# A change to a kernel

A Trainium2 kernel in raw Bass. Each change is traced through the code before it is run; then its result is given, and at the end why.

## The inputs

From the reference program:

~~~python
D_MODEL = 1024
BATCH = 1
SEQ = 256
DEPTH = 2
BRANCH_W = D_MODEL // 2
N_BRANCH = 3
SB_HDIM = 64
SB_HEADS = BRANCH_W // SB_HDIM
SB_QBLOCK = 128
MB_HDIM = 64
MB_HEADS = BRANCH_W // MB_HDIM
MB_BLOCK = 256
MB_TOPK = 3
MB_QCHUNK = 16
ROPE_THETA = 500000.0
ROPE_DIM = MB_HDIM // 4
ML_HEADS = 4
ML_HDIM = BRANCH_W // ML_HEADS
ML_CHUNK = 64
CONV_W = 4
N_GROUPS = 4
EXPERTS_PER_GROUP = 8
N_EXPERTS = N_GROUPS * EXPERTS_PER_GROUP
EXPERT_TOPK = 2
D_EXPERT = D_MODEL // 4
RMS_EPS = 1e-6
P_IN = 10 * BRANCH_W + 2 * ML_HEADS + N_BRANCH * D_MODEL
kernel_name = "hybrid_sb_moba_mlstm_hmoe"
_drawn_inputs = setup_inputs
def setup_inputs(seed: int = 0) -> dict:
    key = jax.random.key(seed)
    ks = jax.random.split(key, 20)
    def nrm(k, shape, scale):
        return jax.random.normal(k, shape, jnp.float32) * scale
    x = nrm(ks[0], (BATCH, SEQ, D_MODEL), 1.0)
    start = jax.random.randint(ks[1], (BATCH,), 0, 4096, dtype=jnp.int32)
    positions = (start[:, None] + jnp.arange(SEQ, dtype=jnp.int32)[None, :]).astype(jnp.int32)
    norm1_g = 1.0 + nrm(ks[2], (DEPTH, D_MODEL), 0.02)
    w_in = nrm(ks[3], (DEPTH, D_MODEL, P_IN), D_MODEL ** -0.5)
    qn_g = 1.0 + nrm(ks[4], (DEPTH, MB_HDIM), 0.02)
    kn_g = 1.0 + nrm(ks[5], (DEPTH, MB_HDIM), 0.02)
    conv_w = nrm(ks[6], (DEPTH, CONV_W, 2 * BRANCH_W), CONV_W ** -0.5)
    i_bias = nrm(ks[7], (DEPTH, ML_HEADS), 0.1)
    f_bias = jnp.linspace(3.0, 6.0, ML_HEADS, dtype=jnp.float32)[None, :] + nrm(ks[8], (DEPTH, ML_HEADS), 0.1)
    ml_gate_b = jnp.concatenate([i_bias, f_bias], axis=-1)
    w_branch = nrm(ks[9], (DEPTH, N_BRANCH, BRANCH_W, D_MODEL), BRANCH_W ** -0.5)
    w_out = nrm(ks[10], (DEPTH, D_MODEL, D_MODEL), D_MODEL ** -0.5)
    norm2_g = 1.0 + nrm(ks[11], (DEPTH, D_MODEL), 0.02)
    w_rg = nrm(ks[12], (DEPTH, D_MODEL, N_GROUPS), D_MODEL ** -0.5)
    b_rg = nrm(ks[13], (DEPTH, N_GROUPS), 0.01)
    w_re = nrm(ks[14], (DEPTH, D_MODEL, N_EXPERTS), D_MODEL ** -0.5)
    b_re = nrm(ks[15], (DEPTH, N_EXPERTS), 0.01)
    w1 = nrm(ks[16], (DEPTH, N_EXPERTS, D_MODEL, D_EXPERT), D_MODEL ** -0.5)
    w3 = nrm(ks[17], (DEPTH, N_EXPERTS, D_MODEL, D_EXPERT), D_MODEL ** -0.5)
    w2 = nrm(ks[18], (DEPTH, N_EXPERTS, D_EXPERT, D_MODEL), D_EXPERT ** -0.5)
    return {"x": x, "positions": positions, "norm1_g": norm1_g, "w_in": w_in,
            "qn_g": qn_g, "kn_g": kn_g, "conv_w": conv_w, "ml_gate_b": ml_gate_b,
            "w_branch": w_branch, "w_out": w_out, "norm2_g": norm2_g,
            "w_rg": w_rg, "b_rg": b_rg, "w_re": w_re, "b_re": b_re,
            "w1": w1, "w3": w3, "w2": w2}
def setup_inputs(seed=0):
    import zlib
    import numpy as np
    out = dict(_drawn_inputs(seed))
    spreads = {}
    factors = {'qn_g': 3.537, 'kn_g': 6.375, 'b_rg': 8.0, 'b_re': 6.714}
    for name, (base, spread) in spreads.items():
        noise = np.random.default_rng([zlib.crc32(name.encode()), seed]).standard_normal(out[name].shape)
        drawn = base * np.exp(spread * noise) if base else spread * noise
        out[name] = jnp.asarray(drawn.astype(out[name].dtype))
    for name, factor in factors.items():
        out[name] = (out[name] * factor).astype(out[name].dtype)
    return out
~~~

## The kernel

This version passes the check below. Parts that the changes do not touch are left out, as marked.

~~~python
from contextlib import ExitStack
import numpy as np
import concourse.bass as bass
from concourse import mybir
ALU = mybir.AluOpType
ACT = mybir.ActivationFunctionType
AX = mybir.AxisListType
F32 = mybir.dt.float32
F32R = mybir.dt.float32r
BF16 = mybir.dt.bfloat16
I32 = mybir.dt.int32
P = 128
SEQ, D = 256, 1024
DEPTH = 2
NT = SEQ // P
NK = D // P
W = D // 2
NC = W // P
HD = 64
HEADS = W // HD
ML_HEADS = 4
# ... lines 22 to 26 left out
NG, NE, FE = 4, 32, D // 4
NR = NG + NE
EPG = NE // NG
CHUNK = 512
COL_IF = 10 * W
COL_GATE = COL_IF + 2 * ML_HEADS
SLOTS = 32
MAX_ROUNDS = SEQ // SLOTS
BATCH = 8
HALF = BATCH // 2
BATCHES = NE // BATCH
PAIRS = NE // 2
# ... lines 39 to 48 stand in the diff
INDEX = {name: i for i, (name, _) in enumerate(CHUNKS)}
BIG = [(n, c) for n, c in CHUNKS if n != "if"]
STREAM = [("in", c) for _, c in BIG] + [("branch", b) for b in range(3)] + [("out", n) for n in range(2)]
PLACE = {n: i for i, (n, _) in enumerate(BIG)}
FIRST_BRANCH, FIRST_OUT = len(BIG), len(BIG) + 3
MIX_UNITS, MIX_PARTS = 2 * len(STREAM), PARTS * len(STREAM)
# ... lines 55 to 60 left out
class Chain:
    def __init__(self, eng, sem):
        self.eng, self.sem, self.n = eng, sem, 0
    def mark(self, ins):
        self.n += 1
        ins.then_inc(self.sem, 1)
        return self.n
    def until(self, n):
        self.eng.wait_ge(self.sem, n)
    def after(self, ins):
        self.until(self.mark(ins))
# ... lines 72 to 80 left out
        engines = (nc.sync, nc.scalar, nc.vector, nc.gpsimd, nc.tensor)
# ... lines 82 to 85 left out
class Region:
    def __init__(self, nc, at, end):
        self.nc, self.at, self.end = nc, at, end
    def sb(self, name, shape, dt=F32):
        tile = self.nc.alloc_sbuf_tensor_at(name, shape, dt, offset=self.at)
        self.at += -(-int(np.prod(shape[1:])) * (2 if dt == BF16 else 4) // 32) * 32
        assert self.at <= self.end, (name, self.at, self.end)
        return tile
    def part(self, size):
        self.at += size
        assert self.at <= self.end, (self.at, self.end)
        return Region(self.nc, self.at - size, self.at)
    def again(self):
        return Region(self.nc, self.at, self.end)
def tensors(nc, ctx):
# ... lines 101 to 104 left out
    end = nc.sbuf_usable_end // 32 * 32
    ctx.enter_context(nc.sbuf_tensor("arena", [P, (end - base) // 4], F32))
    whole = Region(nc, base, end)
    sb = whole.sb
    t.x = sb("x_res", [P, NT, D])
    t.ident, t.trineg, t.tri = (sb(n, [P, P]) for n in ("ident", "trineg", "tri"))
    t.neg_mask, t.ones, t.negones = (sb(n, [P, P]) for n in ("neg_mask", "ones", "negones"))
    t.eps, t.junk = sb("eps", [P, 1]), sb("junk", [P, 1])
    t.fold, t.index, t.index_i = sb("fold", [P, SLOTS]), sb("index", [P, NE]), sb("index_i", [P, NE], I32)
    t.slot_no = sb("slot_no", [P, SLOTS])
    t.in_group, t.in_group_i = sb("index_in_group", [P, NE]), sb("index_in_group_i", [P, NE], I32)
    t.pos_i, t.pos, t.freq = sb("pos_i", [P, NT], I32), sb("pos", [P, NT]), sb("freq", [P, ROT])
# ... lines 117 to 128 stand in the diff
    one = whole.part(36960)
    sb = one.again().sb
# ... lines 131 to 137 left out
    sb = one_b.sb
    units_one = sb("units_over_attention", [P, 4, UNIT])
    t.act1, t.u = sb("silu_h1", [P, 2, SLOTS]), sb("h3_weighted", [P, 2, SLOTS])
    t.lg = sb("logits", [P, NT, NR])
# ... lines 142 to 147 left out
    t.A = sb("assigned", [P, NT, NE], BF16)
    t.most = sb("most_tokens", [P, 2])
# ... lines 150 to 152 left out
    branches = r.sb("branchT_parts", [P, 3, 2, NC, SEQ], F32R)
    t.brT = [branches[:, :, part] for part in range(2)]
    gates_at = r.at
# ... lines 156 to 161 stand in the diff
    once_XT1 = r.again().sb("unit_over_XT1", [P, UNIT])
    XT1 = r.sb("XT1", [P, NK, BATCH * SLOTS])
    t.wif, t.ifT = r.again().sb("w_if", [P, NK, SLOTS]), Region(nc, r.at + 1024, two.end).sb("if_by_feature", [P, SEQ])
    units_gate = r.sb("unit_over_gates", [P, UNIT])
    t.xs = r.again().sb("scaled_x", [P, NT, D])
    once_y = r.again().sb("unit_over_y", [P, UNIT])
    t.yhi, t.ylo = r.sb("y_hi", [P, D], F32R), r.sb("y_lo", [P, D], F32R)
    spare = r.again()
    xn_first.append(r.sb("xn_first_lo", [P, D], F32R))
# ... lines 171 to 177 stand in the diff
    t.ring_a_at = [10, 11, 6, 8]
    three = whole.again()
    sb = three.again().sb
    t.ta, t.tb, t.tw = sb("attn_a", [P, 4, 384]), sb("attn_b", [P, 4, 384]), sb("attn_w", [P, 4, 384])
    t.convw, t.convr = sb("conv_w", [P, 4 * 2 * NC]), sb("conv_rows", [4 * 2 * NC, P])
    sb = spare.sb
# ... lines 184 to 191 left out
    r = three.again()
# ... lines 193 to 200 stand in the diff
    t.ps_a = ctx.enter_context(nc.psum_tensor("ps_a", [P, 4, 512], F32))
# ... lines 202 to 222 left out
    pos_in, sq_done, rs_ready, ach = (ph.sem(n) for n in ("positions_loaded", "sum_sq_done", "rstd_ready", "act_chain"))
# ... lines 224 to 284 left out
    ch, v = chain, nc.vector
# ... lines 286 to 291 left out
    big = float(1.5 * 2 ** 23)
# ... lines 293 to 295 left out
        ch.after(v.scalar_tensor_tensor(out=t.ang[:, :, :], in0=t.turn[:, :, :], scalar=-c,
                                        in1=t.ang[:, :, :], op0=ALU.mult, op1=ALU.add))
    ch.after(v.tensor_scalar(t.turn[:, :, :], t.ang[:, :, :], np.pi / 2, -two_pi, ALU.is_gt, ALU.mult))
    ch.after(v.scalar_tensor_tensor(out=t.turn[:, :, :], in0=t.ang[:, :, :], scalar=np.pi / 2,
                                    in1=t.turn[:, :, :], op0=ALU.add, op1=ALU.add))
# ... lines 301 to 303 left out
def layer(nc, t, d, l):
    ph = Phase(nc, f"l{l}")
    S = ph.sem
    last_layer = l == DEPTH - 1
# ... lines 308 to 320 left out
    hi_ready, lo_ready, part_used = S("high_ready"), S("low_ready"), S("part_used")
# ... lines 322 to 335 left out
    ml_s, ml_p, ml_pt, ml_w, ml_o, ml_e, sig = (S(n) for n in (
        "ml_scores", "ml_probs", "ml_probsT", "ml_probsT_copied", "ml_out", "ml_out_ready", "gates_ready"))
    merged, xm_added, ml_prod = S("merged"), S("x_mixed"), S("ml_product")
# ... lines 339 to 349 stand in the diff
    unit_in = [S(f"unit_in{i}") for i in range(len(t.once) + len(t.ring))]
    unit_used, y_first = S("unit_used"), S("y_first_half")
    sel_ready, selw_ready = S("select_ready"), S("weighted_ready")
    rows_given, rows_act, rows_dve = S("first_rows_given"), S("first_rows_act"), S("first_rows_dve")
# ... lines 354 to 357 left out
    esq_done, esum_ready, next_rs = S("next_sum_sq"), S("next_sum_sq_both"), S("next_rstd")
# ... lines 359 to 361 left out
    of_a_round = [unit_used, y_first, sel_ready, selw_ready, rows_given, rows_act, rows_dve, first_given, first_taken,
                  given, taken, h_copied, silu_h, hid_ready, yhi_done, ylo_done, s_done, s_last, x_added, round_over,
# ... lines 364 to 370 stand in the diff
    order, used, steps = [], [], []
# ... lines 372 to 387 left out
    def use_bank(p):
        nonlocal banks, gathers
        n = p // HALF
        i = gathers - n * len(STEPS)
        if n + 1 < BATCHES and i < len(STEPS):
            steps.append(("gather", (n + 1, i, banks)))
            banks += 1
            gathers += 1
    for p in range(PAIRS):
# ... lines 397 to 399 left out
        else:
            use_bank(p)
            outputs(p - 1)
# ... lines 403 to 432 stand in the diff
        @block.sync
        def _(sp):
            def after_branch(b):
                sp.wait_ge(part_used, PARTS * (FIRST_BRANCH + b + 1))
            def split_last(u):
                sp.wait_ge(lo_ready, 2 * (u + 1))
# ... lines 439 to 479 stand in the diff
                    for src, dst in [
# ... lines 481 to 485 left out
                        sp.dma_start(dst, src).then_inc(smalls, 16)
# ... lines 487 to 489 left out
                if u == MIX_RING + 16:
                    sp.dma_start(t.g2T[:, :], d.norm2_g[l].rearrange("(k p) -> p k", p=P),
                                 allow_slow_non_contiguous=True).then_inc(router_in, 16)
                    for src, dst in [
# ... lines 494 to 498 left out
                        sp.dma_start(dst, src).then_inc(router_in, 16)
                sp.wait_ge(lo_ready, 2 * (u - MIX_RING + 1))
                mixer_unit(sp, t, d, l, u, slot_in[u % MIX_RING])
                units_ahead(u)
# ... lines 503 to 511 stand in the diff
                        sp.sem_clear(s)
# ... lines 513 to 516 left out
            if not last_layer:
                load_gain1(sp, t, d, l + 1)
                for u in range(MIX_RING):
                    sp.wait_ge(unit_used, max(c for n, c in enumerate(used) if place_of(n) == ONCE + t.ring_a_at[u]))
# ... lines 521 to 529 left out
        def _(pool):
# ... lines 531 to 541 left out
        def _(pe):
# ... lines 543 to 549 left out
            def part(i):
                pe.wait_ge(hi_ready, i + 1)
                pe.wait_ge(lo_ready, i + 1)
                return mix_buf(whi, i), mix_buf(wlo, i)
# ... lines 554 to 691 left out
            def ml_out():
                pe.wait_ge(ml_w, 1)
                pe.wait_ge(proj_copied, INDEX["mlv"] + 1)
                for c in range(NC):
                    mm(psA[:, c, 0:256], mlv[:, 0, c * P:(c + 1) * P], tw[:, c, 0:256], start=True, stop=False,
                       skip_group_check=True)
# ... lines 698 to 709 left out
            def branch(b, halves=(0, 1)):
                pe.wait_ge(*((sb_e, 2), (mb_e, 2), (ml_e, 1))[b])
                for half in halves:
                    pair = take_pair()
# ... lines 714 to 721 stand in the diff
            project("if")
# ... lines 723 to 729 left out
            pair = take_pair()
            for q in range(PARTS):
# ... lines 732 to 758 stand in the diff
                    for tt in range(NT):
                        o = (k % 2) * SEQ + tt * P
# ... lines 761 to 781 stand in the diff
            mm(counts[:, NE:2 * NE], t.ones_bf[:, :], t.A[:, 0, :], start=False, stop=True,
               skip_group_check=True).then_inc(counted, 1)
# ... lines 784 to 789 stand in the diff
                        last = mm(dst, part[tt][:, k * P:(k + 1) * P], t.sel[:, tt, :, 0, :],
                                  start=tt == 0 and part is t.xn_hi, stop=tt == NT - 1 and part is t.xn_lo)
                return last
# ... lines 793 to 797 left out
            def select_T(bank, q):
                for j in range(2):
                    for tt in range(NT):
                        o = j * SEQ + tt * P
                        e = 2 * (2 * q + j)
# ... lines 803 to 821 stand in the diff
                    arrived(pe, n + w)
                    unit = unit_buf(n + w).rearrange("p (k n) -> p k n", k=NK)
                    for i in range(2):
                        for c in range(TILES):
                            ins = mm(ps_h[c * SLOTS:(c + 1) * SLOTS, w * FE:(w + 1) * FE], xT[:, 2 * c + i, slots],
                                     unit[:, 2 * c + i, :], start=w == 0 and i == 0, stop=i == 1,
                                     skip_group_check=True)
                            if i == 1:
                                ins.then_inc(unit_used, 1)
# ... lines 831 to 846 left out
            with pe.Fori(0, rounds) as r:
# ... lines 848 to 902 left out
                with pe.If(r + 1 < rounds):
                    pe.wait_ge(s_last, 4)
                    pe.sem_inc(round_over, 1)
# ... lines 906 to 911 stand in the diff
            A = nc.scalar.activation
            splits = [0]
            def split(count):
                for _ in range(count):
# ... lines 916 to 924 left out
                    if i >= SPLITS:
                        act.wait_ge(part_used, i - SPLITS + 1)
                    A(mix_buf(whi, i), mix_raw(i), ACT.Copy).then_inc(hi_ready, 1)
            def x_high(b):
                act.wait_ge(t.gain_in, 16 * (l + 1))
                act.wait_ge(xT_done, b + 1)
                for k in (2 * b, 2 * b + 1):
                    A(aT[0][:, k, :], psA[:, b, (k % 2) * SEQ:(k % 2 + 1) * SEQ], ACT.Copy,
                      scale=t.gain1[:, k:k + 1]).then_inc(xhi, 1)
# ... lines 934 to 1039 left out
            A(brT[0][:, 2], tb[:, :, 0:256], ACT.Copy).then_inc(out_hi, 1)
            split(2); sigmoid(NC + 2 * NK, NC + 3 * NK, "g5")
            nc.scalar.preload_act_table_set(EXP_LN)
            for half in range(2):
                split(2)
                act.wait_ge(merged, 5 + half)
                A(aT[0][:, 4 * half:4 * half + 4, :], gates[:, NC + 4 * half:NC + 4 * half + 4, :],
                  ACT.Copy).then_inc(merged_hi, 1)
            split(8)
            def rstd(tt, summed, done):
                act.wait_ge(summed, tt + 1)
# ... lines 1051 to 1092 stand in the diff
                        ins.then_inc(rows_act, 1)
            first_rows()
            act.wait_ge(rounds_ready, 1)
            rounds = act.value_load(t.rounds[0:1, 0:1], min_val=1, max_val=MAX_ROUNDS)
            with act.Fori(0, rounds) as r:
                for what, arg in steps:
                    if what == "hidden":
                        e, n = arg
                        act.wait_ge(unit_used, used[n + 1])
                        if e:
                            act.wait_ge(given, h_used[e - 1])
                        A(t.h[:, :], ps_h, ACT.Copy).then_inc(h_copied, 1)
                    elif what == "first":
                        kind, q = STEPS[arg]
                        bank = psP[:, arg - NK, :]
# ... lines 1108 to 1115 stand in the diff
                        kind, k = STEPS[i]
                        buf = n % 2
# ... lines 1118 to 1126 left out
                    elif what == "hT":
# ... lines 1128 to 1130 left out
                            act.wait_ge(hid_ready, e)
                        A(t.act1[:, :, :], ps_x[:, 0:2 * SLOTS].rearrange("p (j s) -> p j s", j=2),
# ... lines 1133 to 1140 stand in the diff
                                act.wait_ge(s_done, 2 * (p - 1) + n2 + 1)
                            A(t.yhi[:, n2 * 512:(n2 + 1) * 512], ps_y[:, n2, :], ACT.Copy).then_inc(yhi_done, 1)
                with act.If(r + 1 < rounds):
                    act.wait_ge(x_added, 4)
                    act.sem_inc(round_over, 1)
                    act.wait_ge(go_act, 1)
# ... lines 1147 to 1156 stand in the diff
        def _(dve):
# ... lines 1158 to 1160 left out
            def split(count):
                for _ in range(count):
# ... lines 1163 to 1167 left out
                    v.tensor_tensor(mix_buf(wlo, i), mix_raw(i), mix_buf(whi, i).bitcast(F32),
                                    ALU.subtract).then_inc(lo_ready, 1)
# ... lines 1170 to 1296 left out
            def merge(b, half):
# ... lines 1298 to 1304 left out
                ins = v.tensor_tensor(gb, ps, gb, ALU.mult)
                if b:
                    ch.after(ins)
                    ins = v.tensor_tensor(g0, g0, gb, ALU.add)
# ... lines 1309 to 1326 left out
            v.tensor_tensor(tb[:, :, 0:256], psA[:, :, 0:256], gates[:, 0:NC, :], ALU.mult).then_inc(ml_prod, 1)
            dve.wait_ge(out_hi, 5)
            v.tensor_tensor(brT[1][:, 2], tb[:, :, 0:256], brT[0][:, 2].bitcast(F32), ALU.subtract).then_inc(ml_e, 1)
            split(2); merge(1, 1)
            for half in range(2):
# ... lines 1332 to 1334 left out
                v.tensor_tensor(aT[1][:, o, :], gates[:, NC + 4 * half:NC + 4 * half + 4, :],
                                aT[0][:, o, :].bitcast(F32), ALU.subtract).then_inc(merged_lo, 1)
            split(8)
# ... lines 1338 to 1376 stand in the diff
            place_in_group = bc(t.in_group[:, :], 1, NT)
            n = ch.mark(v.tensor_reduce(t.m1[:, :, :], rest, AX.X, ALU.max))
# ... lines 1379 to 1400 left out
            v.tensor_tensor(t.gexp[:, :, :], groups, bc(t.gmax[:, :], 2, NG), ALU.subtract).then_inc(gexp_in, 1)
# ... lines 1402 to 1404 left out
            v.tensor_tensor(t.er[:, :, :], t.m2[:, :, :], t.m1[:, :, :], ALU.subtract).then_inc(er_in, 1)
            ch.until(n)
            ch.after(v.scalar_tensor_tensor(out=t.key[:, :, :], in0=t.key[:, :, :], scalar=-64.0,
                                               in1=place_in_group, op0=ALU.mult, op1=ALU.add))
            ch.after(v.tensor_reduce(t.kmin[:, :, :], key, AX.X, ALU.min))
# ... lines 1410 to 1419 stand in the diff
                "p (t e) -> p t e", t=NT), scalar=1.0, in1=t.A[:, :, :], op0=ALU.add, op1=ALU.mult))
            def select(n, again):
                ex = slice(n * BATCH, (n + 1) * BATCH)
                for tt in range(NT):
                    v.tensor_tensor(t.sel[:, tt, :, again, :], bc(t.slot_no[:, :], 1, BATCH),
                                    bc(t.place[:, tt, ex], 2, SLOTS), ALU.is_equal).then_inc(sel_ready, 1)
            def weigh(n, chain):
                ex = slice(n * BATCH, (n + 1) * BATCH)
                dve.wait_ge(sel_ready, 2 * NT * (n + 1))
                for tt in range(NT):
                    v.tensor_tensor(t.selw[:, tt], t.sel[:, tt, :, 0, :].bitcast(F32), bc(t.comb[:, tt, ex], 2, SLOTS),
# ... lines 1431 to 1442 stand in the diff
            ch.after(v.tensor_scalar(t.w1[:, :, :], t.er[:, :, :], 1.0, None, ALU.add))
# ... lines 1444 to 1461 stand in the diff
            with dve.Fori(0, rounds) as r:
                for what, arg in steps:
# ... lines 1464 to 1468 left out
                    elif what == "gather" and arg[1] == len(STEPS) - 1 and arg[0] < BATCHES - 1:
                        n, _, uses = arg
# ... lines 1471 to 1550 left out
~~~

## The check

Each version is built for the chip and then run in the instruction-level simulator with its race detector on. The run must end, and the outputs must be finite and agree with the reference within bounds. A version can fail by a data race, a semaphore race, a deadlock, NaN or inf, wrong values, a read of memory that it has not written, or a refusal by the build. The simulator fills memory that was never written with NaN and refuses most reads of bytes that still belong to an earlier tile.

## Change 1, to the kernel above

~~~diff
--- before.py
+++ after.py
@@ -39,10 +39,11 @@
 UNIT = 2048
 PART = UNIT // 2
 SPLITS = 6
+ONCE_UNITS = (4, 5, 9)
 MIX_RING = 4
 PARTS = 4
 TILES = P // SLOTS
-EXP_LN = "natural_log_exp_and_others"
+EXP_LN, SILU = "natural_log_exp_and_others", "silu_and_others"
 CHUNKS = [("sbq", 0), ("sbk", W), ("sbv", 2 * W), ("if", COL_IF), ("mlq", 6 * W), ("mlk", 7 * W),
           ("mbq", 3 * W), ("mbk", 4 * W), ("mlv", 8 * W), ("mbv", 5 * W), ("mlo", 9 * W)]
 CHUNKS += [(f"g{i}", COL_GATE + i * CHUNK) for i in range(3 * D // CHUNK)]
@@ -117,12 +118,13 @@
     t.ang, t.turn, t.sin, t.cos = (sb(n, [P, NT, ROT]) for n in ("ang", "turn", "sin", "cos"))
     t.gain1, t.g2T, t.g2K = sb("gain1", [P, NK]), sb("gain2_by_feature", [P, NK]), sb("gain2_by_weight_row", [P, NK])
     t.rs = sb("rstd", [P, NT])
-    t.sq = sb("sum_sq", [P, NT, 2])
+    t.sq = sb("sum_sq", [P, NT, 3])
     t.msum = sb("sum_sq_both", [P, NT])
     t.wr, t.br = sb("w_router", [P, NK, NR]), sb("b_router", [P, NR])
     t.tri_bf, t.ones_bf = sb("tri_strict_bf", [P, P], BF16), sb("ones_bf", [P, P], BF16)
     t.comb, t.place = sb("combine", [P, NT, NE]), sb("place", [P, NT, NE])
     t.rounds = sb("rounds", [1, 1], I32)
+    whole.part(-whole.at % 64)
     t.ring_a = sb("weight_ring", [P, MIX_RING, UNIT])
     split_buffers = whole.again()
     t.whi, t.wlo = (sb(f"w_{n}", [P, SPLITS, PART], F32R) for n in ("high", "low"))
@@ -156,6 +158,7 @@
     t.gates = r.sb("gates", [P, NC + 3 * NK, SEQ])
     r = two.again()
     xn_second = [r.sb(f"xn_second_{n}", [P, D], F32R) for n in ("hi", "lo")]
+    once_selT = r.again().sb("unit_over_selectT", [P, UNIT])
     t.selT = [r.sb(f"selectT{i}", [P, HALF, SEQ], F32R) for i in range(2)]
     units_branch = r.sb("units_over_branches", [P, 3, UNIT])
     xn_first = [r.sb("xn_first_hi", [P, D], F32R)]
@@ -171,7 +174,7 @@
     t.xn_hi, t.xn_lo = ([first, second] for first, second in zip(xn_first, xn_second))
     units_split = split_buffers.sb("units_over_splits", [P, 6, UNIT])
     one_, split_ = ([b[:, i, :] for i in range(n)] for b, n in ((units_one, 4), (units_split, 6)))
-    t.once = [once_XT1[:, :], once_y[:, :]]
+    t.once = [once_y[:, :], once_XT1[:, :], once_selT[:, :]]
     t.ring = [one_[0], one_[2], one_[1], one_[3], units_branch[:, 0, :], units_branch[:, 1, :], t.ring_a[:, 2, :],
               units_gate[:, :], t.ring_a[:, 3, :], units_branch[:, 2, :], t.ring_a[:, 0, :], t.ring_a[:, 1, :]]
     t.ring += [split_[i] for i in (0, 3, 1, 4, 2, 5)]
@@ -193,8 +196,9 @@
     sb = r.sb
     t.xT = three.again().sb("xT_router", [P, NK, SEQ])
     t.XT = [sb("XT0", [P, NK, BATCH * SLOTS]), XT1]
+    sel_at = r.at
     t.sel, t.selw = sb("select", [P, NT, BATCH, 2, SLOTS], F32R), sb("select_weighted", [P, NT, BATCH, SLOTS])
-    t.xg = r.again().sb("x_grouped", [P, D])
+    t.xg = [Region(nc, at, three.end).sb(f"x_grouped_{n}", [P, D]) for n, at in (("first", sel_at), ("second", r.at))]
     t.cw = [sb(f"slot_weight{i}", [P, BATCH * SLOTS]) for i in range(2)]
     t.h = sb("h", [P, 2 * FE])
     t.hid = [sb(f"hid{i}", [P, 2, 2, SLOTS]) for i in range(2)]
@@ -339,11 +343,13 @@
     ang_ready, trig_ready = S("angles_ready"), S("trig_ready")
     dch, ach = S("dve_chain"), S("act_chain")
     router_in, wr_ready = S("router_loads"), S("router_scaled")
-    out_first, if_T, xg_ready = S("out_first_tile"), S("if_T_copied"), S("x_grouped")
+    out_first, if_T = S("out_first_tile"), S("if_T_copied")
+    xg_ready = [S("x_grouped_first"), S("x_grouped_second")]
     x_tr, xT_first, xT_second = S("x_transposed"), S("xT_first_half"), S("xT_second_half")
     sq_done, msum_ready, rs_ready = S("sum_sq_done"), S("sum_sq_both"), S("rstd_ready")
     most_counted = S("most_counted")
     xn_hi_done, xn_lo_done = S("xn_hi_done"), S("xn_lo_done")
+    out_third, xT_third, xT_last = S("out_third_quarter"), S("xT_third_quarter"), S("xT_last_quarter")
     logits_done, gexp_in, gexp_done, er_in, er_done, picked, counted, rounds_ready = (S(n) for n in (
         "logits_done", "group_exp_in", "group_exp_done", "ratio_in", "ratio_done", "picked", "counted",
         "rounds_ready"))
@@ -364,7 +370,7 @@
                   round_chain, again_chain, *unit_in]
     psP, psA = t.ps_a, t.ps_b
     ps_h, ps_x, ps_y = t.ps_b[:, 0, :], t.ps_b[:, 1, :], t.ps_b[:, 2:4, :]
-    logits = [psP[:, 2, 64 * tt:64 * tt + NR] for tt in range(NT)]
+    logits = [psA[:, tt, 0:NR] for tt in range(NT)]
     counts = psP[:, 3, :]
     SMALLS = 8
     ROUTER = 6
@@ -403,30 +409,35 @@
             use_bank(p)
         hidden_T(2 * p)
         hidden(2 * p + 1)
+        if p == 1:
+            steps.append(("first_selT", 0))
         if p:
             use_bank(p)
             steps.append(("scatter", p - 1))
         hidden_T(2 * p + 1)
-        use_bank(p)
+        if p:
+            use_bank(p)
     outputs(PAIRS - 1)
     steps.append(("scatter", PAIRS - 1))
     ONCE, RING = len(t.once), len(t.ring)
     PLACES = ONCE + RING
+    ring_units = [n for n in range(len(order)) if n not in ONCE_UNITS]
+    turn = {n: i for i, n in enumerate(ring_units)}
     y_used = [used[n] for what, arg in steps if what == "y" for n in arg[1:]]
     def mix_raw(i):
         return t.ring_a[:, i // 2 % MIX_RING, i % 2 * PART:(i % 2 + 1) * PART].rearrange("p (k n) -> p k n", k=2)
     def mix_buf(w, i):
         return w[:, i % SPLITS, :].rearrange("p (k n) -> p k n", k=2)
     def place_of(n):
-        return n if n < ONCE else ONCE + (n - ONCE) % RING
+        return ONCE_UNITS.index(n) if n in ONCE_UNITS else ONCE + turn[n] % RING
     def unit_buf(n):
-        return t.once[n] if n < ONCE else t.ring[(n - ONCE) % RING]
+        return t.once[ONCE_UNITS.index(n)] if n in ONCE_UNITS else t.ring[turn[n] % RING]
     def load_unit(sp, n):
         kind, e = order[n]
         src = {"w1": d.w1, "w3": d.w3, "w2": d.w2}[kind][l, e].rearrange("(p k) n -> p (k n)", p=P)
         sp.dma_start(unit_buf(n), src).then_inc(unit_in[place_of(n)], 16)
     def arrived(eng, n):
-        eng.wait_ge(unit_in[place_of(n)], 16 * (1 if n < ONCE else (n - ONCE) // RING + 1))
+        eng.wait_ge(unit_in[place_of(n)], 16 * (1 if n in ONCE_UNITS else turn[n] // RING + 1))
     def first_bank(k):
         return psP[:, k // 2, k % 2 * 256:(k % 2 + 1) * 256]
     with nc.Block(no_gpsimd_drain=True) as block:
@@ -439,41 +450,43 @@
             def units_ahead(u):
                 if u == 33:
                     sp.wait_ge(mb_t, 1)
-                    load_unit(sp, 2)
+                    load_unit(sp, ring_units[0])
                 elif u == 35:
                     sp.wait_ge(mb_s, 2)
-                    load_unit(sp, 3)
+                    load_unit(sp, ring_units[1])
                 elif u == 37:
                     sp.wait_ge(mb_o, 2)
                     sp.wait_ge(d_ready, 1)
-                    load_unit(sp, 4)
+                    load_unit(sp, ring_units[2])
                 elif u == 38:
                     sp.wait_ge(ml_s, 1)
-                    load_unit(sp, 5)
+                    load_unit(sp, ring_units[3])
                     after_branch(0)
-                    load_unit(sp, 6)
+                    load_unit(sp, ring_units[4])
                 elif u == MIX_UNITS - 1:
                     after_branch(1)
-                    load_unit(sp, 7)
+                    load_unit(sp, ring_units[5])
                     split_last(38)
-                    load_unit(sp, 8)
+                    load_unit(sp, ring_units[6])
                     sp.wait_ge(merged, 4)
-                    load_unit(sp, 9)
+                    load_unit(sp, ring_units[7])
                     split_last(39)
-                    load_unit(sp, 10)
+                    load_unit(sp, ring_units[8])
                     after_branch(2)
-                    load_unit(sp, 11)
+                    load_unit(sp, ring_units[9])
                     sp.wait_ge(merged, 6)
-                    load_unit(sp, 1)
+                    load_unit(sp, ONCE_UNITS[0])
                     split_last(40)
-                    load_unit(sp, 12)
+                    load_unit(sp, ring_units[10])
                     sp.wait_ge(merged_lo, 2)
-                    load_unit(sp, 0)
+                    load_unit(sp, ONCE_UNITS[1])
                     split_last(41)
-                    load_unit(sp, 13)
-                    for n in range(14, PLACES):
-                        sp.wait_ge(part_used, MIX_PARTS - SPLITS + 2 * ((n - 14) // 2 + 1))
-                        load_unit(sp, n)
+                    load_unit(sp, ring_units[11])
+                    for i in range(12, RING):
+                        sp.wait_ge(part_used, MIX_PARTS - SPLITS + 2 * ((i - 12) // 2 + 1))
+                        if i == RING - 2:
+                            load_unit(sp, ONCE_UNITS[2])
+                        load_unit(sp, ring_units[i])
             for u in range(MIX_RING, MIX_UNITS):
                 if u == MIX_RING + 2:
                     sp.wait_ge(wif_zeroed, 1)
@@ -503,9 +516,9 @@
             sp.wait_ge(rounds_ready, 1)
             rounds = sp.value_load(t.rounds[0:1, 0:1], min_val=1, max_val=MAX_ROUNDS)
             with sp.Fori(0, rounds) as r:
-                for n in range(PLACES, len(order)):
-                    sp.wait_ge(unit_used, used[n - RING])
-                    load_unit(sp, n)
+                for i in range(RING, len(ring_units)):
+                    sp.wait_ge(unit_used, used[ring_units[i - RING]])
+                    load_unit(sp, ring_units[i])
                 with sp.If(r + 1 < rounds):
                     sp.wait_ge(round_over, 3)
                     for s in of_a_round:
@@ -714,8 +727,7 @@
                     for q in range(2):
                         by_feature(PARTS * (FIRST_BRANCH + b) + 2 * half + q, pair, [x[:, b] for x in brT], q, NC)
             def router(k, tt):
-                return mm(logits[tt], t.xT[:, k, tt * P:(tt + 1) * P], t.wr[:, k, :], start=k == 0 and tt == 0,
-                          stop=k == NK - 1, skip_group_check=True)
+                return mm(logits[tt], t.xT[:, k, tt * P:(tt + 1) * P], t.wr[:, k, :], start=k == 0, stop=k == NK - 1)
             project("sbq"); project("sbk"); project("sbv")
             pe.wait_ge(smalls, 16 * SMALLS)
             tr(psA[:, 0, 0:32], convr[:, :], t.ident[0:32, 0:32]).then_inc(cw_t, 1)
@@ -732,27 +744,30 @@
                 pe.wait_ge(merged_lo, q // 2 + 1)
                 by_token(PARTS * FIRST_OUT + q, pair, aT, q)
             pair = take_pair()
-            def out_tile(tt, q):
+            def out_part(dst, tt, q, cols):
                 hi, lo = part(PARTS * (FIRST_OUT + 1) + q)
                 for k in range(2):
                     row = 2 * q + k
                     xh, xl = (x[:, row, tt * P:(tt + 1) * P] for x in aT)
-                    mm(pair[:, tt, :], xh, hi[:, k, :], start=row == 0, stop=False)
-                    mm(pair[:, tt, :], xh, lo[:, k, :], start=False, stop=False)
-                    last = mm(pair[:, tt, :], xl, hi[:, k, :], start=False, stop=row == NK - 1)
+                    mm(dst, xh, hi[:, k, cols], start=row == 0, stop=False)
+                    mm(dst, xh, lo[:, k, cols], start=False, stop=False)
+                    last = mm(dst, xl, hi[:, k, cols], start=False, stop=row == NK - 1)
                 return last
-            def second_half(tt):
-                pe.wait_ge(xm_added, tt + 2)
-                for k in range(4, NK):
-                    last = tr(psA[:, 2 + tt, (k - 4) * P:(k - 3) * P], t.x[:, tt, k * P:(k + 1) * P], t.ident[:, :])
+            def out_tile(q):
+                return out_part(pair[:, 0, :], 0, q, slice(0, CHUNK))
+            def third_quarter(q):
+                return out_part(pair[:, 1, 0:256], 1, q, slice(0, 256))
+            def last_quarter(q):
+                return out_part(psP[:, 3, 0:256], 1, q, slice(256, CHUNK))
+            def transposed(dst, tt, first, count):
+                for k in range(first, first + count):
+                    last = tr(dst[:, (k - first) * P:(k - first + 1) * P], t.x[:, tt, k * P:(k + 1) * P], t.ident[:, :])
                 last.then_inc(x_tr, 1)
-            def logits_second(tt):
-                pe.wait_ge(xT_second, tt + 1)
-                for k in range(4, NK):
-                    last = router(k, tt)
-                last.then_inc(logits_done, 1)
+            def idle_work(count):
+                for _ in range(count):
+                    mm(ps_y[:, 0, 0:P], t.ident[:, :], t.ones[:, :], start=True, stop=True)
             for q in range(2):
-                out_tile(0, q)
+                out_tile(q)
             pe.wait_ge(xm_added, 1)
             for b in range(2):
                 for k in (2 * b, 2 * b + 1):
@@ -761,21 +776,39 @@
                         last = tr(psA[:, b, o:o + P], t.x[:, tt, k * P:(k + 1) * P], t.ident[:, :])
                 last.then_inc(x_tr, 1)
             for q in range(2, PARTS):
-                last = out_tile(0, q)
+                last = out_tile(q)
             last.then_inc(out_first, 1)
-            out_tile(1, 0).then_inc(part_used, 1)
+            third_quarter(0)
+            last_quarter(0).then_inc(part_used, 1)
             pe.wait_ge(xT_first, 2)
             pe.wait_ge(wr_ready, 1)
             for tt in range(NT):
                 for k in range(4):
                     router(k, tt)
-            out_tile(1, 1).then_inc(part_used, 1)
-            second_half(0)
-            for q in range(2, PARTS):
-                out_tile(1, q).then_inc(part_used, 1)
-            logits_second(0)
-            second_half(1)
-            logits_second(1)
+            third_quarter(1)
+            last_quarter(1).then_inc(part_used, 1)
+            pe.wait_ge(xm_added, 2)
+            transposed(psA[:, 2, :], 0, 4, 4)
+            third_quarter(2)
+            last_quarter(2).then_inc(part_used, 1)
+            pe.wait_ge(xT_second, 1)
+            for k in range(4, NK):
+                last = router(k, 0)
+            last.then_inc(logits_done, 1)
+            third_quarter(3).then_inc(out_third, 1)
+            last_quarter(3).then_inc(part_used, 1)
+            pe.wait_ge(xm_added, 3)
+            transposed(psA[:, 3, :], 1, 4, 2)
+            pe.wait_ge(xm_added, 4)
+            transposed(psA[:, 2, :], 1, 6, 2)
+            pe.wait_ge(xT_third, 1)
+            for k in (4, 5):
+                router(k, 1)
+            pe.wait_ge(xT_last, 1)
+            for k in (6, 7):
+                last = router(k, 1)
+            last.then_inc(logits_done, 1)
+            idle_work(12)
             pe.wait_ge(picked, 1)
             mm(counts[:, 0:2 * NE], t.tri_bf[:, :], t.A[:, :, :].rearrange("p t e -> p (t e)"), start=True, stop=True,
                skip_group_check=True)
@@ -784,6 +817,7 @@
             for tt in range(NT):
                 last = mm(ps_x[:, 0:NE], t.ones_bf[:, :], t.A[:, tt, :], start=tt == 0, stop=tt == NT - 1)
             last.then_inc(most_counted, 1)
+            idle_work(2)
             def rows(dst, k):
                 for tt in range(NT):
                     for part in (t.xn_hi, t.xn_lo):
@@ -803,19 +837,25 @@
                         last = tr(bank[:, o:o + P], t.sel[:, tt, e:e + 2].rearrange("p e d s -> p (e d s)").bitcast(F32), t.ident[:, :])
                 return last
             def first_rows():
-                pe.wait_ge(xn_hi_done, NT)
-                pe.wait_ge(xn_lo_done, NT)
-                pe.wait_ge(sel_ready, NT)
-                for k in range(NK):
-                    last = rows(first_bank(k), k)
-                    if k % 2:
-                        last.then_inc(rows_given, 1)
+                for tt in range(NT):
+                    pe.wait_ge(sel_ready, tt + 1)
+                    pe.wait_ge(xn_hi_done, tt + 1)
+                    for k in range(NK):
+                        features = slice(k * P, (k + 1) * P)
+                        mm(first_bank(k), t.xn_hi[tt][:, features], t.sel[:, tt, :, 0, :], start=tt == 0 and k % 2 == 0,
+                           stop=False, skip_group_check=True)
+                        if k == 0:
+                            pe.wait_ge(xn_lo_done, tt + 1)
+                        last = mm(first_bank(k), t.xn_lo[tt][:, features], t.sel[:, tt, :, 0, :], start=False,
+                                  stop=tt == NT - 1, skip_group_check=True)
+                        if tt == NT - 1 and k % 2:
+                            last.then_inc(rows_given, 1)
             def hidden(e, n):
                 if e:
                     pe.wait_ge(h_copied, e)
                 else:
-                    pe.wait_ge(rows_act, 2)
-                    pe.wait_ge(rows_dve, 2)
+                    pe.wait_ge(rows_act, 3)
+                    pe.wait_ge(rows_dve, 1)
                 slots = slice(e % BATCH * SLOTS, (e % BATCH + 1) * SLOTS)
                 xT = t.XT[e // BATCH % 2]
                 for w in range(2):
@@ -906,6 +946,8 @@
                     pe.wait_ge(go_pe, 1)
                     pe.sem_clear(go_pe)
                     first_rows()
+            if not last_layer:
+                idle_work(24)
         @block.scalar
         def _(act):
             ch = Chain(act, ach)
@@ -1051,42 +1093,48 @@
                 r = t.rs[:, tt:tt + 1]
                 ch.after(A(r, t.msum[:, tt:tt + 1], ACT.Ln, bias=t.eps[:, :], scale=1.0 / D))
                 A(r, r, ACT.Exp, scale=-0.5).then_inc(done, 1)
-            def square(tt, n, done):
-                if n or tt:
-                    act.wait_ge(done, 2 * n + tt)
-                A(t.selw[:, :, :, :].rearrange("p t e s -> p (t e s)"), t.x[:, tt, n * CHUNK:(n + 1) * CHUNK], ACT.Square,
-                  accum_out=t.sq[:, tt, n:n + 1]).then_inc(done, 1)
+            def square(tt, cols, i, done, before):
+                if before:
+                    act.wait_ge(done, before)
+                A(t.selw[:, :, :, :].rearrange("p t e s -> p (t e s)")[:, 0:cols.stop - cols.start], t.x[:, tt, cols],
+                  ACT.Square, accum_out=t.sq[:, tt, i:i + 1]).then_inc(done, 1)
+            halves = [slice(n * CHUNK, (n + 1) * CHUNK) for n in range(2)]
             def grouped(b):
                 return b.rearrange("p (k q) -> p k q", k=NK)
             act.wait_ge(merged_lo, 2)
             act.wait_ge(xm_added, 1)
             for tt in range(NT):
-                square(tt, 0, sq_done)
+                square(tt, halves[0], 0, sq_done, tt)
             for b in range(2):
                 act.wait_ge(x_tr, b + 1)
                 A(t.xT[:, 2 * b:2 * b + 2, :], psA[:, b, :].rearrange("p (k n) -> p k n", k=2),
                   ACT.Copy).then_inc(xT_first, 1)
-            A(grouped(t.xg[:, :])[:, :, 0:P // 2], t.x[:, 1, 0:CHUNK].rearrange("p (q k) -> p k q", k=NK),
-              ACT.Copy).then_inc(xg_ready, 1)
+            A(grouped(t.xg[1][:, :])[:, :, 0:P // 2], t.x[:, 1, 0:CHUNK].rearrange("p (q k) -> p k q", k=NK),
+              ACT.Copy).then_inc(xg_ready[1], 1)
+            def x_normalised(tt, parts):
+                act.wait_ge(rs_ready, tt + 1)
+                act.wait_ge(xg_ready[tt], parts)
+                A(t.xn_hi[tt][:, :], t.xg[tt][:, :], ACT.Copy, scale=t.rs[:, tt:tt + 1]).then_inc(xn_hi_done, 1)
             act.wait_ge(xm_added, 2)
-            square(0, 1, sq_done)
+            square(0, halves[1], 1, sq_done, 2)
             rstd(0, msum_ready, rs_ready)
-            act.wait_ge(rs_ready, 1)
-            A(grouped(t.xn_hi[0][:, :]), t.x[:, 0, :].rearrange("p (q k) -> p k q", k=NK), ACT.Copy,
-              scale=t.rs[:, 0:1]).then_inc(xn_hi_done, 1)
+            x_normalised(0, 2)
             act.wait_ge(xm_added, 3)
-            square(1, 1, sq_done)
+            square(1, slice(CHUNK, CHUNK + 256), 1, sq_done, 3)
+            act.wait_ge(x_tr, 4)
+            A(t.xT[:, 4:6, P:], psA[:, 3, 0:256].rearrange("p (k n) -> p k n", k=2), ACT.Copy).then_inc(xT_third, 1)
+            act.wait_ge(xm_added, 4)
+            square(1, slice(CHUNK + 256, D), 2, sq_done, 4)
             rstd(1, msum_ready, rs_ready)
-            act.wait_ge(rs_ready, 2)
-            act.wait_ge(xg_ready, 2)
-            A(t.xn_hi[1][:, :], t.xg[:, :], ACT.Copy, scale=t.rs[:, 1:2]).then_inc(xn_hi_done, 1)
+            x_normalised(1, 3)
             act.wait_ge(gexp_in, 1)
             A(t.gexp[:, :, :], t.gexp[:, :, :], ACT.Exp).then_inc(gexp_done, 1)
             act.wait_ge(er_in, 1)
             A(t.er[:, :, :], t.er[:, :, :], ACT.Exp).then_inc(er_done, 1)
+            nc.scalar.preload_act_table_set(SILU)
             act.wait_ge(router_in, 16 * ROUTER)
             def first_rows():
-                for k in (0, 1, 4, 5):
+                for k in range(6):
                     act.wait_ge(rows_given, k // 2 + 1)
                     ins = A(t.XT[0][:, k, :], first_bank(k), ACT.Copy, scale=t.g2K[:, k:k + 1])
                     if k % 2:
@@ -1108,8 +1156,9 @@
                         act.wait_ge(first_given, arg - NK + 1)
                         if kind == "weights":
                             A(t.cw[0][:, :], bank[:, 0:256], ACT.Copy).then_inc(first_taken, 1)
-                        else:
-                            A(t.selT[0][:, 2 * q:2 * q + 2, :], bank.rearrange("p (q n) -> p q n", n=SEQ),
+                    elif what == "first_selT":
+                        for q in range(2):
+                            A(t.selT[0][:, 2 * q:2 * q + 2, :], psP[:, 1 + q, :].rearrange("p (q n) -> p q n", n=SEQ),
                               ACT.Copy).then_inc(first_taken, 1)
                     elif what == "gather":
                         n, i, uses = arg
@@ -1133,8 +1182,6 @@
                           ACT.Silu).then_inc(silu_h, 1)
                     elif what == "y":
                         p, n = arg
-                        if p == PAIRS - 1:
-                            nc.scalar.preload_act_table_set(EXP_LN)
                         for n2 in range(2):
                             act.wait_ge(*((y_first, TILES * (p + 1)), (unit_used, used[n]))[n2])
                             if p:
@@ -1147,10 +1194,11 @@
                     act.sem_clear(go_act)
                     first_rows()
             if not last_layer:
+                nc.scalar.preload_act_table_set(EXP_LN)
                 for n in range(2):
                     for tt in range(NT):
                         act.wait_ge(x_added, 2 * n + tt + 1)
-                        square(tt, n, esq_done)
+                        square(tt, halves[n], n, esq_done, 2 * n + tt)
                 for tt in range(NT):
                     rstd(tt, esum_ready, next_rs)
         @block.vector
@@ -1338,39 +1386,47 @@
             out = [psP[:, 2 * (i % 2):2 * (i % 2) + 2, :] for i in (len(CHUNKS) + 6, len(CHUNKS) + 7)]
             dve.wait_ge(part_used, PARTS * (FIRST_OUT + 1))
             v.tensor_tensor(t.x[:, :, 0:CHUNK], out[0], t.x[:, :, 0:CHUNK], ALU.add).then_inc(xm_added, 1)
-            dve.wait_ge(out_first, 1)
-            dve.wait_ge(xm_added, 1)
-            def add_second(tt):
-                v.tensor_tensor(t.x[:, tt, CHUNK:], out[1][:, tt, :], t.x[:, tt, CHUNK:], ALU.add).then_inc(xm_added, 1)
+            def group_x(tt, cols, added):
+                dve.wait_ge(xm_added, added)
+                v.tensor_copy(t.xg[tt][:, :].rearrange("p (k q) -> p k q", k=NK)[:, :, cols.start // NK:cols.stop // NK],
+                              t.x[:, tt, cols].rearrange("p (q k) -> p k q", k=NK)).then_inc(xg_ready[tt], 1)
+            def add_out(tt, ps, cols):
+                v.tensor_tensor(t.x[:, tt, cols], ps, t.x[:, tt, cols], ALU.add).then_inc(xm_added, 1)
             def sum_squares(tt, squared, count, done):
                 dve.wait_ge(squared, count)
                 v.tensor_tensor(t.msum[:, tt:tt + 1], t.sq[:, tt, 0:1], t.sq[:, tt, 1:2], ALU.add).then_inc(done, 1)
-            def copy_xT(tt):
-                dve.wait_ge(x_tr, tt + 3)
-                v.tensor_copy(t.xT[:, 4:, tt * P:(tt + 1) * P],
-                              psA[:, 2 + tt, :].rearrange("p (k n) -> p k n", k=4)).then_inc(xT_second, 1)
-            def grouped(b):
-                return b.rearrange("p (k q) -> p k q", k=NK)
-            add_second(0)
+            def low(tt):
+                dve.wait_ge(xn_hi_done, tt + 1)
+                v.scalar_tensor_tensor(out=t.xn_lo[tt][:, :], in0=t.xg[tt][:, :], scalar=t.rs[:, tt:tt + 1],
+                                       in1=t.xn_hi[tt][:, :].bitcast(F32), op0=ALU.mult,
+                                       op1=ALU.subtract).then_inc(xn_lo_done, 1)
+            def logits_out(tt):
+                dve.wait_ge(logits_done, tt + 1)
+                dve.wait_ge(rs_ready, tt + 1)
+                return ch.mark(v.scalar_tensor_tensor(out=t.lg[:, tt, :], in0=logits[tt], scalar=t.rs[:, tt:tt + 1],
+                                                      in1=t.br[:, :], op0=ALU.mult, op1=ALU.add))
+            third, last = slice(CHUNK, CHUNK + 256), slice(CHUNK + 256, D)
+            group_x(0, slice(0, CHUNK), 1)
+            dve.wait_ge(out_first, 1)
+            add_out(0, out[1][:, 0, :], slice(CHUNK, D))
+            group_x(0, slice(CHUNK, D), 2)
             sum_squares(0, sq_done, 3, msum_ready)
-            copy_xT(0)
-            dve.wait_ge(xn_hi_done, 1)
-            v.scalar_tensor_tensor(out=grouped(t.xn_lo[0][:, :]), in0=t.x[:, 0, :].rearrange("p (q k) -> p k q", k=NK),
-                                   scalar=t.rs[:, 0:1], in1=grouped(t.xn_hi[0][:, :].bitcast(F32)), op0=ALU.mult,
-                                   op1=ALU.subtract).then_inc(xn_lo_done, 1)
+            low(0)
+            dve.wait_ge(x_tr, 3)
+            v.tensor_copy(t.xT[:, 4:, 0:P], psA[:, 2, :].rearrange("p (k n) -> p k n", k=4)).then_inc(xT_second, 1)
+            dve.wait_ge(out_third, 1)
+            add_out(1, out[1][:, 1, 0:256], third)
+            group_x(1, third, 3)
             dve.wait_ge(part_used, MIX_PARTS)
-            add_second(1)
-            dve.wait_ge(xm_added, 3)
-            v.tensor_copy(grouped(t.xg[:, :])[:, :, P // 2:],
-                          t.x[:, 1, CHUNK:].rearrange("p (q k) -> p k q", k=NK)).then_inc(xg_ready, 1)
-            copy_xT(1)
-            sum_squares(1, sq_done, 4, msum_ready)
-            dve.wait_ge(logits_done, 2)
-            dve.wait_ge(rs_ready, 2)
-            for tt in range(NT):
-                n = ch.mark(v.scalar_tensor_tensor(out=t.lg[:, tt, :], in0=logits[tt], scalar=t.rs[:, tt:tt + 1],
-                                                   in1=t.br[:, :], op0=ALU.mult, op1=ALU.add))
-            ch.until(n)
+            add_out(1, psP[:, 3, 0:256], last)
+            group_x(1, last, 4)
+            logits_out(0)
+            dve.wait_ge(x_tr, 5)
+            v.tensor_copy(t.xT[:, 6:, P:], psA[:, 2, 0:256].rearrange("p (k n) -> p k n", k=2)).then_inc(xT_last, 1)
+            dve.wait_ge(sq_done, 5)
+            v.scalar_tensor_tensor(out=t.msum[:, 1:2], in0=t.sq[:, 1, 0:1], scalar=t.sq[:, 1, 1:2], in1=t.sq[:, 1, 2:3],
+                                   op0=ALU.add, op1=ALU.add).then_inc(msum_ready, 1)
+            ch.until(logits_out(1))
             four = "p t (g e) -> p t g e"
             groups, rest = t.lg[:, :, 0:NG], t.lg[:, :, NG:].rearrange(four, g=NG)
             em, key, oh1, oh2, A = (b[:, :, :].rearrange(four, g=NG) for b in (t.em, t.key, t.oh1, t.oh2, t.A))
@@ -1410,10 +1466,6 @@
             ch.after(v.tensor_tensor(oh2, key, bc(t.kmin[:, :, :], 3, EPG), ALU.is_equal))
             ch.after(v.tensor_tensor(A, oh1, oh2, ALU.add))
             v.tensor_tensor(A, A, bc(t.ohg[:, :, :], 3, EPG), ALU.mult).then_inc(picked, 1)
-            dve.wait_ge(xn_hi_done, 2)
-            v.scalar_tensor_tensor(out=t.xn_lo[1][:, :], in0=t.xg[:, :], scalar=t.rs[:, 1:2],
-                                   in1=t.xn_hi[1][:, :].bitcast(F32), op0=ALU.mult,
-                                   op1=ALU.subtract).then_inc(xn_lo_done, 1)
             dve.wait_ge(picked, 1)
             dve.wait_ge(counted, 1)
             ch.after(v.scalar_tensor_tensor(out=t.place[:, :, :], in0=counts[:, 0:2 * NE].rearrange(
@@ -1431,12 +1483,19 @@
                                     ALU.mult).then_inc(selw_ready, 1)
                 chain.after(v.tensor_scalar(t.place[:, :, ex], t.place[:, :, ex], -float(SLOTS), None, ALU.add))
             def first_rows():
-                for k in (2, 3, 6, 7):
+                for k in (6, 7):
                     dve.wait_ge(rows_given, k // 2 + 1)
                     ins = v.tensor_scalar(t.XT[0][:, k, :], first_bank(k), t.g2K[:, k:k + 1], None, ALU.mult)
                     if k % 2:
                         ins.then_inc(rows_dve, 1)
             select(0, 0)
+            low(1)
+            big = float(1.5 * 2 ** 23)
+            dve.wait_ge(most_counted, 1)
+            ch.after(v.tensor_reduce(t.most[:, 0:1], ps_x[:, 0:NE], AX.X, ALU.max))
+            ch.after(v.tensor_scalar(t.most[:, 1:2], t.most[:, 0:1], SLOTS / 2 - 0.5, 1.0 / SLOTS, ALU.add, ALU.mult))
+            ch.after(v.tensor_scalar(t.most[:, 1:2], t.most[:, 1:2], big, -big, ALU.add, ALU.add))
+            v.tensor_copy(t.rounds[:, :], t.most[0:1, 1:2]).then_inc(rounds_ready, 1)
             dve.wait_ge(gexp_done, 1)
             ch.after(v.tensor_reduce(t.gsum[:, :], t.gexp[:, :, :], AX.X, ALU.add))
             dve.wait_ge(er_done, 1)
@@ -1444,18 +1503,12 @@
             ch.after(v.tensor_tensor(t.w1[:, :, :], t.w1[:, :, :], bc(t.gsum[:, :], 2, NG), ALU.mult))
             ch.after(v.reciprocal(t.w1[:, :, :], t.w1[:, :, :]))
             ch.after(v.tensor_tensor(t.w1[:, :, :], t.w1[:, :, :], t.ohg[:, :, :], ALU.mult))
+            first_rows()
             ch.after(v.tensor_tensor(t.w2[:, :, :], t.w1[:, :, :], t.er[:, :, :], ALU.mult))
             v.tensor_tensor(oh1, oh1, bc(t.w1[:, :, :], 3, EPG), ALU.mult)
             ch.after(v.tensor_tensor(oh2, oh2, bc(t.w2[:, :, :], 3, EPG), ALU.mult))
             ch.after(v.tensor_tensor(t.comb[:, :, :], t.oh1[:, :, :], t.oh2[:, :, :], ALU.add))
-            big = float(1.5 * 2 ** 23)
-            dve.wait_ge(most_counted, 1)
-            ch.after(v.tensor_reduce(t.most[:, 0:1], ps_x[:, 0:NE], AX.X, ALU.max))
-            ch.after(v.tensor_scalar(t.most[:, 1:2], t.most[:, 0:1], SLOTS / 2 - 0.5, 1.0 / SLOTS, ALU.add, ALU.mult))
-            ch.after(v.tensor_scalar(t.most[:, 1:2], t.most[:, 1:2], big, -big, ALU.add, ALU.add))
-            v.tensor_copy(t.rounds[:, :], t.most[0:1, 1:2]).then_inc(rounds_ready, 1)
             select(0, 1)
-            first_rows()
             weigh(0, ch)
             rounds = dve.value_load(t.rounds[0:1, 0:1], min_val=1, max_val=MAX_ROUNDS)
             rch = Chain(dve, round_chain)
~~~

### Trace

1. Hunks in order.
- Constants: `ONCE_UNITS = (4, 5, 9)`, `SILU`.
- Memory: `t.sq` gets 3 columns, a 64-byte alignment, `once_selT`, `t.once` of three, `t.xg` of two.
- Semaphores: `xg_ready` pair, `out_third`, `xT_third`, `xT_last`. `logits` move to psA banks 0 and 1.
- Steps: `first_selT` added, one `use_bank` dropped at p=0. Unit placement through `turn`.
- Sync: unit numbers go through `ring_units` and `ONCE_UNITS`.
- PE: second out tile split into quarters, `idle_work`, `first_rows` with tt outermost.
- Scalar: new squares, `x_normalised`, table preloads.
- Vector: `group_x`, `low`, `logits_out`, moved rounds and `first_rows`.

2. Unit placement. `RING` is 12+6=18. The first 18 ring units are 0-3, 6-8, 10-20. With 4, 5, 9 they are exactly units 0..20, and `PLACES` is 21. Loop indices 12..17 replace 14..19, one ring slot each. In the loop i=18 waits for `used[ring_units[0]]` before loading unit 21 over unit 0, and the last is i=92. `arrived` asks 16 × (turn//18+1). The round reload is left out; a reload of `range(PLACES)` would cover the same set.

3. Do the once buffers fall free before overwriting? By the printed steps hidden(0), hidden(1), hidden(2), outputs(0), hidden(3) come in that order, so units 4,5 belong to hidden(2) and 9 to hidden(3), if `order` appends at use; its lines are left out. `A(t.selT[0]...)` in `first_selT` follows Scalar's hidden(3) step, which did `act.wait_ge(unit_used, used[n + 1])`, unit 9. The y copies similarly follow hidden(2). The first gather into XT1 now comes at p=1, after hidden(2) on PE. This is why the p=0 `use_bank` had to go.

4. Are there still enough gathers? `banks` uses at p=1,2,3 are 4 each, 12 in all. The weights bank and two select banks index from `NK`, so `STEPS` looks to be 11 long. 12 covers 11.

5. Load of unit 9: `if i == RING - 2` is i=16, where the wait is MIX_PARTS-6+2·3 = MIX_PARTS. The select buffers are 2×4096 bytes, one unit exactly. What lies there earlier is in left-out lines; the sizes fit `aT`, whose last reads are the out matmuls. The final `part_used` is on `last_quarter(3)`, and MATMULs complete in program order on TensorE (the Trainium skill, "TensorE: Matmul & The Clock Gate"). That closes it on this reading.

6. Does delaying selT block PE? psP banks 1 and 2 hold it until `first_selT`. Scatter(0) comes after that step in the list. The two earlier gathers at p=1 are the question: if they waited for `first_taken`=3, PE would stop before hidden(3) and Scalar would never reach it. The bank a gather takes is left out. `hidden` waiting for `given, h_used[e - 1]` suggests gathers share psA banks with h transposes, with psP for the scatter. No printed line shows a cycle. Likewise PE and Vector need no branch for the new step kind unless their chains end in an unseen `else`.

7. `xg[0]` is 4096 bytes on `sel` (2·8·2·32·4 = 4096); `xg[1]` is on cw0, cw1, h (1024+1024+2048). Sel at three+8192 lies over `attn_b`. `group_x(0, ...)` writes it after `dve.wait_ge(out_hi, 5)` and Vector's own `ml_e` read. `select(0, 0)` overwrites it after `low(0)` waited `xn_hi_done` 1, so Scalar's read is over, and Vector's own read precedes through chained operations. `low(1)` reads xg[1] after select but before `weigh`; cw0 needs selw, and h needs `xn_lo_done` 2 through `first_rows`. All closed.

8. `xg_ready[1]` collects one Scalar and two Vector increments; its only wait is the full 3. Column slices: 0-64, 64-96, 96-128, covering all. `low` gets its own copies' completion through `xn_hi_done`, since Scalar waited for 2 or 3 first.

9. Out quarters. `third_quarter` uses psP bank 1, `last_quarter` bank 3; bank 3 held `out[0]`, read before `xm_added` 1, for which PE waited. Each opens with `start=row == 0` in its own bank. `part_used` still gets 4. Vector reads bank 1 after `out_third` while PE writes only bank 3, and reads bank 3 after MIX_PARTS.

10. psA. Router groups open in banks 0 and 1 after `xT_first` 2. `x_tr` runs 1,2 (banks 0,1), 3 (bank 2), 4 (bank 3), 5 (bank 2 again). The reuse follows `pe.wait_ge(xT_second, 1)`, whose copy read bank 2. Scalar reads bank 3 at 4; Vector reads bank 2 at 5. `idle_work(12)` writes bank 2 after `xT_last`. `most_counted` writes bank 1 after `picked`, which follows `ch.until(logits_out(1))`. `idle_work(24)` follows the last scatter, which needs y copied; those waits are left out.

11. Cycle check: `low(0)` needs Scalar's normalise, which needs `sq_done` 3 and `xg_ready[0]` 2, both fed by `xm_added` 2 and `out_first`. Then `xT_second` frees PE to logits and `out_third`; Vector adds (3), Scalar squares, PE transposes; add (4), x_tr 5, `xT_last`; `sq_done` 5 gives msum. No wait points backward.

12. Squares chain before=0,1,2,3,4 on the 512-element `selw`; the final loop gives 0,1,2,3. The 3-column tile is still 32 padded bytes. `msum[1]` adds columns 0,1,2.

13. `first_rows`. k=0 hi with start clears bank 0's bits; k=1 finds them clear and overwrites, which "PSUM — Partial Sum Buffer" in the Trainium skill gives as a working idiom for disjoint columns. tt=1 accumulates. `rows_given` fires on each odd k of tt=1. Bank 3 held counts, read by `place` before `sel_ready`. Scalar makes 3 `rows_act` (k=1,3,5), Vector 1 (k=7); `hidden` waits 3 and 1.

14. Vector's `first_rows` before `comb`: needs `rows_given` 4, whose inputs `sel_ready` 2 and `xn_lo_done` 2 are issued earlier. `rounds` now comes earlier; its `ps_x` read still precedes `rows_dve`, so h transposes cannot collide.

15. Tables: `SILU` is preloaded before the loop, `EXP_LN` after it and before `rstd`. Loop bodies keep one set. Whether the name `silu_and_others` exists the Trainium skill does not say. The other build risk is the alignment, at most 32 bytes given 32-byte rounding; the total cannot be formed.

16. Forecast: no fault follows from the printed lines. The riskiest new access is Scalar's write of `selT[0]` over unit 9, closed by `act.wait_ge(unit_used, used[n + 1])` at hidden(3). Residual risk lies in unseen gather banks, step dispatch and space. A pass is expected.

Verdict before the run: it passes the check (chance of passing: 80 in 100).

### Result

The version passed the check. It also gave the right result on a Trainium2 chip.

## Why change 1 passed

A near version failed with a data race:

~~~text
RaceCondition: Single-core race (core 0)
READ(gates_119) without proper synchronization with prior op WRITE(unit_over_y_133) that updates l0_unit_in0 to 16, but this READ only waited on l0_unit_in0 >= 0. The prior op is SDMA packets on HWDGE queue of SP (qSPDynamicHW) engines 0,1,2,3,4,5,6,7,8,9,10,11,12,13,14,15 (#61 on engine 0).
Prior Instruction I-380 :  SP DMACopy wait:S[l0_part_used]>=68 out=[dt.float32@unit_over_y_133_set:[[2048, 128], [1, 2048]]] in=[dt.float32@in_w1_dram_set+524288:[[2048, 128], [1, 2048]]] queue=qSPDynamicHW mode=Copy oob_is_err=True cce_op=AluOpType.bypass single_packet=False ant_dge_precooked=True  update:S[l0_unit_in0]+=16
[cut]
~~~

From that version to this one:

~~~diff
--- before.py
+++ after.py
@@ -451,17 +451,17 @@
                 if u == 33:
                     sp.wait_ge(mb_t, 1)
-                    load_unit(sp, 0)
+                    load_unit(sp, ring_units[0])
                 elif u == 35:
                     sp.wait_ge(mb_s, 2)
-                    load_unit(sp, 1)
+                    load_unit(sp, ring_units[1])
                 elif u == 37:
                     sp.wait_ge(mb_o, 2)
                     sp.wait_ge(d_ready, 1)
-                    load_unit(sp, 2)
+                    load_unit(sp, ring_units[2])
                 elif u == 38:
                     sp.wait_ge(ml_s, 1)
-                    load_unit(sp, 3)
+                    load_unit(sp, ring_units[3])
                     after_branch(0)
-                    load_unit(sp, 4)
+                    load_unit(sp, ring_units[4])
                 elif u == MIX_UNITS - 1:
                     after_branch(1)
~~~

A place where this change can break is the early prefetch, as the near version shows. Units 4, 5 and 9 now have buffers of their own, so a unit's number no longer tells which buffer it fills or which wait frees that buffer. After `after_branch(0)` this version loads `ring_units[4]`, which is unit 6: `turn` 4, so `t.ring[4]`, `units_branch[:, 0, :]`, the buffer that wait serves. Unit 4 goes to `once_y` only after `sp.wait_ge(merged, 6)`, through `load_unit(sp, ONCE_UNITS[0])`.

The near version wrote `load_unit(sp, 4)` at the early place. `ONCE_UNITS.index(4)` is 0, hence `unit_over_y` and `l0_unit_in0`. The message's wait of 68 is `PARTS * (FIRST_BRANCH + 1)` = 4 × 17, branch 0's wait. Its source offset 524288 is 2 × 1024 × 256, expert 2's w1. The message names the reader's tensor, `gates`, but not the reading instruction; likely it is one of the gate reads that `merged` 6 covers. The literals 0 to 3 equal `ring_units[0]` to `ring_units[3]`, so those four edits are inert.

The deciding rule comes from code and message: a load over reused bytes must be ordered after the compute engines' reads of those bytes.

The trace in hindsight. The forecast was right. Step 2 came nearest: its list 0-3, 6-8, 10-20 makes `ring_units[4]` unit 6, but it tested only the later loads and never matched the early ones with their waits. Step 3 asked when the once buffers are released, not when loading them is safe, so the `gates` bytes under `once_y` went unexamined. Step 16 named the `selT` write as riskiest; the near run shows this one.

Steps 3, 5, 6 and 10 rested partly on left-out lines. The message's offset supports step 3: unit 4 is expert 2's w1. The pass settles, for this run, step 6's cycle and step 15's name and space. It settles the reload in step 2 only if the run took a second round, which nothing printed shows.

To carry over. When prefetched units are remapped to other buffers, compute for each load call the buffer its number now selects, and check that the wait in front covers the last reader of those bytes.
